# A change to a kernel

A Trainium2 kernel in raw Bass. Each change is traced through the code before it is run; then its result is given, and at the end why.

## The inputs

From the reference program:

~~~python
D_MODEL = 1024
BATCH = 1
SEQ = 2048
DEPTH = 1
PLE_DIM = 256
HEAD_DIM = 64
DIFF_HEADS = 4
DIFF_QK = 2 * HEAD_DIM
DIFF_V = 2 * HEAD_DIM
DIFF_WIDTH = DIFF_HEADS * DIFF_V
DIL_HEADS = 8
DIL_WIDTH = DIL_HEADS * HEAD_DIM
DIL_PATTERNS = ((128, 1), (512, 4), (2048, 16))
MIX_WIDTH = DIFF_WIDTH + DIL_WIDTH
Q_BLOCK = 128
NORM_EPS = 1e-6
MASK_VALUE = -1e30
IN_SPLIT_SIZES = (
    DIFF_HEADS * DIFF_QK,
    DIFF_HEADS * DIFF_QK,
    DIFF_WIDTH,
    DIL_WIDTH,
    DIL_WIDTH,
    DIL_WIDTH,
    MIX_WIDTH,
)
IN_WIDTH = sum(IN_SPLIT_SIZES)
IN_SPLIT_IDX = tuple(int(v) for v in np.cumsum(IN_SPLIT_SIZES)[:-1])
N_MIXERS = 4
EPS = 1e-6
NEG = -1e30
BIG = 1e30
T5_BUCKETS = 32
T5_MAX_DIST = 128
ATTN_HEADS = 16
HEAD_DIM_2 = D_MODEL // ATTN_HEADS
KV_HEADS = 4
GQA = ATTN_HEADS // KV_HEADS
SWA_WINDOW = 128
RWKV_HEAD = 64
RWKV_HEADS = D_MODEL // RWKV_HEAD
RWKV_LORA_W = 64
RWKV_LORA_A = 64
RWKV_GN_EPS = 64e-5
NSA_CMP_LEN = 32
NSA_CMP_STRIDE = 16
LRU_C = 8.0
def setup_inputs(seed=0):
    out = dict(first_inputs(seed))
    for name, value in second_inputs(seed + 1).items():
        if name != "x":
            out[name + "_2"] = value
    return out
def setup_inputs(seed=0):
    import zlib
    import numpy as np
    out = dict(_drawn_inputs(seed))
    spreads = {}
    factors = {'mix_norm_g': 4.568,
     'diff_q_norm_g': 8.0,
     'diff_k_norm_g': 8.0,
     'lambda_q1': 7.343,
     'lambda_k2': 8.0,
     'diff_sub_norm_g': 8.0,
     'dil_q_norm_g': 8.0,
     'dil_k_norm_g': 8.0,
     'ple_norm_g': 200.0,
     'norm_g_2': 6.755,
     'a_sinks_2': 64.0}
    for name, (base, spread) in spreads.items():
        noise = np.random.default_rng([zlib.crc32(name.encode()), seed]).standard_normal(out[name].shape)
        drawn = base * np.exp(spread * noise) if base else spread * noise
        out[name] = __import__('jax').numpy.asarray(drawn.astype(out[name].dtype))
    for name, factor in factors.items():
        out[name] = (out[name] * factor).astype(out[name].dtype)
    return out
~~~

## The kernel

This version passes the check below. Parts that the changes do not touch are left out, as marked.

~~~python
import math
from contextlib import ExitStack
import numpy as np
import concourse.bass as bass
from concourse import mybir
ALU = mybir.AluOpType
ACT = mybir.ActivationFunctionType
F32 = mybir.dt.float32
F32R = mybir.dt.float32r
BF16 = mybir.dt.bfloat16
AX_X = mybir.AxisListType.X
P = 128
S = 2048
# ... lines 14 to 16 left out
HD = 64
# ... lines 18 to 24 left out
GROUP = Q_HEADS // KV_HEADS
# ... lines 26 to 35 left out
    def sb(self, name, shape, dt=F32):
        return self.stack.enter_context(self.nc.sbuf_tensor(f"{self.name}_{name}", shape, dt))
    def banks(self, name, n):
        return self.stack.enter_context(self.nc.psum_tensor(f"{self.name}_{name}", [P, n, BANK], F32))
    def sem(self, name):
        self.counters.append(self.stack.enter_context(self.nc.semaphore(f"{self.name}_{name}")))
        return self.counters[-1]
# ... lines 43 to 49 left out
        first = nums[0]
# ... lines 51 to 58 left out
def constants(nc, ph):
    ident = ph.sb("ident", [P, P])
# ... lines 61 to 63 left out
    return {"ident": ident, "heads2": heads2, "eps": eps, "carry": carry}
def fill_constants(nc, c):
    with Phase(nc, "c") as ph:
# ... lines 67 to 70 left out
        def _(pool):
            pool.memset(c["ident"][:, :], 0.0).then_inc(filled, 1)
# ... lines 73 to 75 left out
            pool.affine_select(out=c["ident"][:, :], in_=c["ident"][:, :], compare_op=ALU.not_equal, fill=1.0,
# ... lines 77 to 84 left out
class InOutputs:
# ... lines 86 to 91 left out
    def store(self, sp, kind, col, k, stage, arrived):
        if kind == "rows":
            sp.dma_start(self.rows_v[2 * col + k // 4][k % 4], stage.rearrange("p (t n) -> p t n", n=P)).then_inc(arrived, 16)
        elif kind == "silu_cols":
            sp.dma_start(self.z_v[2 * (col - 12) + k // 4][:, 4 * (k % 4):4 * (k % 4) + 4],
                         stage.rearrange("p (t n) -> p t n", n=P)).then_inc(arrived, 16)
        else:
            sp.dma_start(self.cols[2 * col + k // 4][:, (k % 4) * BANK:(k % 4 + 1) * BANK], stage)\
# ... lines 100 to 102 left out
class SwaOutputs:
# ... lines 104 to 110 left out
    def store(self, sp, kind, col, k, stage, arrived):
        ct, tiles = k // 4, slice(4 * (k % 4), 4 * (k % 4) + 4)
        if kind == "rows":
            sp.dma_start(self.v_v[ct][k % 4], stage.rearrange("p (t n) -> p t n", n=P)).then_inc(arrived, 16)
        else:
            for part in range(2):
                side, j, half = place_of(2 * (2 * (col - 6) + ct) + part)
                sp.dma_start(self.z_v[4 * side + j][half][:, tiles],
                             stage[part * HD:(part + 1) * HD].rearrange("p (t n) -> p t n", n=P)).then_inc(arrived, 16)
    def store_part(self, eng, kind, col, k, part, stage, arrived):
        ct, tiles = k // 4, slice(4 * (k % 4), 4 * (k % 4) + 4)
        view, first = (self.q_v, 2 * (2 * col + ct)) if kind == "split_scaled" else (self.k_v, 2 * ct)
        for half in range(2):
            eng.dma_start(view[part][first + half][:, tiles],
                          stage[half * HD:(half + 1) * HD].rearrange("p (t n) -> p t n", n=P)).then_inc(arrived, 16)
# ... lines 126 to 176 left out
def first_projection(nc, c, x, gain, w, outputs, next_loads, lasting, qk):
# ... lines 178 to 182 left out
    ROOMS = 4
# ... lines 184 to 222 left out
    side_users = [[final_no(*f) for f in finals if f[2] == side and kind_of(f[0], side) in ("head_norm", "rows")]
                  for side in range(2)]
    def wait_side_bank(eng, n, j):
        users = side_users[j]
        at = users.index(final_no(pair_of(n), final_of(n), j))
        if at >= 1:
            eng.wait_ge(staged[users[at - 1] % ROOMS], users[at - 1] // ROOMS + 1)
# ... lines 230 to 247 left out
    def wait_norm_bank(eng, m):
        users = [k for k in range(m) if norm_bank_no(k) == norm_bank_no(m)]
        if users:
            g, i = users[-1] // QUAD_OUT, users[-1] % QUAD_OUT
            f = final_no(g, i, 0)
            eng.wait_ge(staged[f % ROOMS], f // ROOMS + 1)
# ... lines 254 to 273 left out
    with Phase(nc, "p") as ph:
        ident, heads2, eps = c["ident"], c["heads2"], c["eps"]
# ... lines 276 to 322 left out
        staged = ph.sems("staged", ROOMS)
# ... lines 324 to 353 left out
        def _(sp):
            def store(n):
                g, i = pair_of(n), final_of(n)
                c_half, t_half = side_of(g, i)
                for j in range(2):
                    f = final_no(g, i, j)
                    col, kind = IN_PAIRS[g % len(IN_PAIRS)][j]
                    sp.wait_ge(staged[f % ROOMS], f // ROOMS + 1)
# ... lines 362 to 396 left out
        def _(pool):
            def invert_mean(t):
# ... lines 399 to 402 left out
                pool.tensor_scalar(inv[:, t:t + 1], stat[:, t:t + 1], 1.0 / D, EPS, ALU.mult, ALU.add).then_inc(rooted, 1)
# ... lines 404 to 409 left out
            def sum_s1(g):
                for n in (2, 3):
                    inputs.wait_w(pool, g, n)
                pool.tensor_tensor(inputs.place(2), inputs.place(2), inputs.place(3), ALU.add).then_inc(x_summed, 1)
# ... lines 414 to 464 left out
        def _(act):
# ... lines 466 to 529 left out
            def gate_plain(n):
# ... lines 531 to 533 left out
                act.activation(z[:, r], bank_of(n, 1), ACT.Silu).then_inc(staged[r], 1)
            def gate(n, j):
                r = room_at(n, j)
                act.wait_ge(summed, sums(n, j))
                act.activation(z[:, r], z[:, r], ACT.Silu).then_inc(staged[r], 1)
# ... lines 539 to 557 left out
            def keep_rows(n):
                r = row_at(n)
                act.wait_ge(row_turned, r + 1)
                act.activation(z[:, room_at(n, 1)], aux[:, 1], ACT.Copy).then_inc(staged[room_at(n, 1)], 1)
# ... lines 562 to 655 left out
        def _(dve):
# ... lines 657 to 665 left out
            def square_rows(t):
                inputs.wait_x(dve, t)
                rows = inputs.slot(t).rearrange("p (a n) -> p a n", a=2)
                dve.tensor_tensor_reduce(turn_bank(t), rows, rows, 1.0, 0.0, ALU.mult, ALU.add, stat[:, t:t + 1])\
# ... lines 670 to 704 left out
            def add_parts(n, j):
# ... lines 706 to 721 left out
                dve.tensor_tensor(out, bank_of(n, j), other[:, j], ALU.add).then_inc(summed, 1)
                if form == 5:
                    dve.tensor_tensor(u_a[:, j], bank_of(n, j), u_a[:, j], ALU.add).then_inc(summed, 1)
            def normalise(n):
# ... lines 726 to 733 left out
                dve.scalar_tensor_tensor(out=z[:, r], in0=z[:, r], scalar=g_tab[:, gain_at:gain_at + 1], in1=norm_bank(m),
                                         op0=ALU.mult, op1=ALU.mult).then_inc(staged[r], 1)
# ... lines 736 to 793 left out
        def _(pe):
            def transposes(t):
# ... lines 796 to 799 left out
                for kt in range(KT):
                    mm = pe.transpose(out[:, kt // 4, (kt % 4) * P:(kt % 4 + 1) * P],
                                      inputs.slot(t)[:, kt * P:(kt + 1) * P], ident[:, :])
                mm.then_inc(turned, 1)
            def turn_half(h):
                pe.wait_ge(normed, FIRST_TILES + h // 2 + 1)
                pe.wait_ge(raw_by_dve, FIRST_TILES + h)
                for k in range(4):
                    mm = pe.transpose(aux[:, 0, k * P:(k + 1) * P], half_slot(h)[:, k * P:(k + 1) * P], ident[:, :])
                mm.then_inc(turned, 1)
            def turn_rows(n, j):
                pe.wait_ge(summed, sums(n, j))
                wait_side_bank(pe, n, j)
                for b in range(4):
                    mm = pe.transpose(aux[:, 1, b * P:(b + 1) * P], z[:, room_at(n, j), b * P:(b + 1) * P], ident[:, :])
# ... lines 815 to 821 left out
            def wait_plain(n, j):
# ... lines 823 to 825 left out
                else:
                    pe.wait_ge(staged[r], final_no(0, final_of(n), 1) // ROOMS + 1)
# ... lines 828 to 875 left out
def second_projection(nc, c, inputs, outputs, next_inputs, lasting, sq_sums):
# ... lines 877 to 911 left out
    def wait_low_room(eng, g, i, j):
        before = QUAD_OUT * g + i
# ... lines 914 to 920 left out
        else:
            eng.wait_ge(staged[j], before)
# ... lines 923 to 928 left out
    with Phase(nc, "s") as ph:
        ident = c["ident"]
# ... lines 931 to 962 left out
        staged = ph.sems("staged", 2)
# ... lines 964 to 979 left out
        def _(sp):
            def store(g, i):
                c_half, t_half = SIDE_OF_FINAL[i]
                for j in range(2):
# ... lines 984 to 986 left out
                    sp.wait_ge(staged[j], QUAD_OUT * g + i + 1)
# ... lines 988 to 1003 left out
        def _(pool):
            rest = inv[:, READY:NT]
            pool.tensor_scalar(rest, sq_sums[:, READY:NT], 1.0 / D, EPS, ALU.mult, ALU.add).then_inc(rooted, 1)
# ... lines 1007 to 1018 left out
        def _(act):
# ... lines 1020 to 1062 left out
            def finish(g, i, j):
# ... lines 1064 to 1068 left out
                if kind == "silu_cols":
                    act.activation(out_hi[:, j], out_lo[:, j], ACT.Silu).then_inc(staged[j], 1)
                    if (g, i, j) == (*LAST, 1):
                        c_half, t_half = SIDE_OF_FINAL[i]
                        act.wait_ge(staged[j], QUAD_OUT * g + i + 1)
# ... lines 1074 to 1115 left out
        def _(dve):
# ... lines 1117 to 1120 left out
            def sum_s1(g):
                for n in (2, 3):
                    inputs.wait_w(dve, g, n)
                dve.tensor_tensor(inputs.place(2), inputs.place(2), inputs.place(3), ALU.add).then_inc(x_summed, 1)
# ... lines 1125 to 1176 left out
            def add_parts(n, j):
# ... lines 1178 to 1188 left out
                dve.scalar_tensor_tensor(out=out[:, j], in0=bank_of(n, j), scalar=scale_of(g, j), in1=other[:, j],
                                         op0=ALU.mult, op1=ALU.add).then_inc(summed, 1)
                if form == 5:
                    dve.scalar_tensor_tensor(out=u_a[:, j], in0=bank_of(n, j), scalar=scale_of(g, j), in1=u_a[:, j],
                                             op0=ALU.mult, op1=ALU.add).then_inc(summed, 1)
            def finish(g, i, j):
                if kind_of(g, j) in SPLITS:
                    dve.wait_ge(z_hi_made, hi_no[g, i, j])
                    dve.tensor_tensor(out_lo[:, j].bitcast(F32R), out_lo[:, j], out_hi[:, j], ALU.subtract)\
                       .then_inc(staged[j], 1)
            def keep_rows(g, i, j):
# ... lines 1200 to 1202 left out
                dve.tensor_copy(out_hi[:, j], aux[:, r % 2]).then_inc(staged[j], 1)
# ... lines 1204 to 1260 left out
        def _(pe):
            def transposes(t):
# ... lines 1263 to 1266 left out
                for kt in range(KT):
                    mm = pe.transpose(out[:, kt // 4, (kt % 4) * P:(kt % 4 + 1) * P],
                                      inputs.slot(t)[:, kt * P:(kt + 1) * P], ident[:, :])
                mm.then_inc(turned, 1)
            def turn_rows(g, i, j):
# ... lines 1272 to 1275 left out
                if r >= 2:
                    pe.wait_ge(staged[j], QUAD_OUT * g + i - 1 if i >= 2 else QUAD_OUT * (g - len(SWA_PAIRS)) + i + 3)
                for b in range(4):
                    mm = pe.transpose(aux[:, r % 2, b * P:(b + 1) * P], out_lo[:, j, b * P:(b + 1) * P], ident[:, :])
                mm.then_inc(row_turned, 1)
            for n in range(PRODUCTS):
                g, form = n // FORMS, n % FORMS
                half = g // len(SWA_PAIRS)
                for j in range(2):
# ... lines 1285 to 1303 left out
                    if j == 1 and n >= 2 and (n - 1) % FORMS in FINAL_OF_FORM:
                        for side in range(2):
                            if kind_of((n - 1) // FORMS, side) == "rows":
                                turn_rows((n - 1) // FORMS, FINAL_OF_FORM[(n - 1) % FORMS], side)
# ... lines 1308 to 1337 left out
class DilatedBias:
# ... lines 1339 to 1341 left out
    def __init__(self, ph, carry):
        self.tables = ph.sb("tables", [P, 2, 4, 2 * P], F32R)
        self.own = ph.sb("own", [P, 2, 4, P], F32R)
# ... lines 1345 to 1360 left out
    def fill(self, pool, ident, piece):
        near, tables, own, slopes = self.near[:, 0], self.tables, self.own, self.slopes
# ... lines 1363 to 1368 left out
        elif piece == 1:
            pool.memset(own[:, :].bitcast(F32), 0.0).then_inc(self.made, 1)
            pool.memset(slopes[:, :].bitcast(F32), 0.0).then_inc(self.made, 1)
            pool.wait_ge(self.made, 2)
        elif piece < 6:
            side, half = (piece - 2) // 2, (piece - 2) % 2
            at = slice(side * HD, (side + 1) * HD)
            first = REACH - (half - side) * HD
            pool.tensor_copy(tables[at, half], near[at, first:first + 2 * P].unsqueeze(1).to_broadcast([HD, 4, 2 * P]))\
                .then_inc(self.made, 1)
            for to in (0, 3):
                pool.tensor_copy(own[at, half, to], near[at, first + REACH:first + REACH + P]).then_inc(self.made, 1)
            pool.wait_ge(self.made, 3 * piece - 1)
        else:
# ... lines 1383 to 1387 left out
            side = piece - 6
            at = slice(side * HD, (side + 1) * HD)
            for n in range(self.FACTORS):
                pool.tensor_scalar(slopes[at, n, HD:2 * HD], ident[at, at], 2.0 ** (2 * n - DIL_HEADS + 1 - side), None,
# ... lines 1392 to 1395 left out
def diff_attention(nc, c, inputs, wait_z_stored, lambdas, cols, rows, a_rows, a_sums, a_squares, bias):
# ... lines 1397 to 1403 left out
    with Phase(nc, "d") as ph:
        ident = c["ident"]
# ... lines 1406 to 1448 left out
        valued = ph.sem("valued")
# ... lines 1450 to 1477 left out
        def _(sp):
# ... lines 1479 to 1488 left out
            for m in range(UNITS):
# ... lines 1490 to 1496 left out
                if t == 3 and 1 <= h and h + 1 < DIFF_HEADS:
                    sp.wait_ge(valued, NT * h)
# ... lines 1499 to 1504 left out
        def _(pool):
# ... lines 1506 to 1523 left out
            def add_out(m):
                pool.wait_ge(a_copied, m + 1)
                if m >= 4:
                    pool.wait_ge(a_stored[m % 4], 16 * (m // 4))
                    pool.wait_ge(a_squared, m - 3)
                pool.tensor_tensor(a_out[:, m % 4], a_parts[:, m % 2, 0], a_parts[:, m % 2, 1], ALU.add).then_inc(a_added, 1)
# ... lines 1530 to 1536 left out
            for m in range(UNITS):
                h, t, n = m // NT, m % NT, (m + 7) // 4
                add_out(m)
# ... lines 1540 to 1542 left out
                if h + 1 < DIFF_HEADS:
# ... lines 1544 to 1547 left out
                    if t in FILLED_AT and 3 * h + FILLED_AT.index(t) < bias.PIECES:
                        pool.wait_ge(a_added, m + 1)
                        bias.fill(pool, ident, 3 * h + FILLED_AT.index(t))
        @block.scalar
        def _(act):
# ... lines 1553 to 1569 left out
            def move(m, r):
                group, side = r // 2, r % 2
                act.wait_ge(turned, 2 * m + group + 1)
                if m >= 2 and r == 0:
                    act.wait_ge(valued, m - 1)
                act.activation(w_t[:, m % 2, 8 * group:8 * group + 8, side * HD:(side + 1) * HD],
                               turn[:, side].rearrange("p (b n) -> p b n", n=HD), ACT.Copy).then_inc(moved, 1)
            def copy_out(m):
                act.wait_ge(valued, m + 1)
                if m >= 2:
                    act.wait_ge(a_added, m - 1)
                act.activation(a_parts[:, m % 2], out[:, :, 0:VW], ACT.Copy).then_inc(a_copied, 1)
# ... lines 1582 to 1588 left out
            for m in range(-2, UNITS + 2):
                if m >= 2:
                    copy_out(m - 2)
# ... lines 1592 to 1607 left out
        def _(dve):
            def lambda_sums():
                dve.wait_ge(lam_loaded, 64)
                for n in range(2):
                    dve.tensor_tensor_reduce(lam_in[:, 2 * n], lam_in[:, 2 * n], lam_in[:, 2 * n + 1], 1.0, 0.0,
                                             ALU.mult, ALU.add, lam[:, n:n + 1]).then_inc(lam_step, 1)
            def lambda_of_exps():
# ... lines 1615 to 1617 left out
                dve.tensor_scalar(lam[:, 5:6], lam[:, 4:5], -LAM_INIT, None, ALU.add).then_inc(lam_step, 1)
# ... lines 1619 to 1626 left out
            def bias_and_top(m, s, half):
# ... lines 1628 to 1639 left out
                dve.tensor_tensor_reduce(
                    e[:, m % 3, s, half * HALF:(half + 1) * HALF],
                    score[:, 2 * half:2 * half + 2].rearrange("p a b -> p (a b)"),
                    dist[:, at:at + HALF], 2.0 ** (-2 * (h + 1)), bound, ALU.add, ALU.min,
# ... lines 1644 to 1654 left out
            def mix(m):
                dve.wait_ge(weighed, m + 1)
                dve.scalar_tensor_tensor(out=e[:, m % 3, 0], in0=e[:, m % 3, 1], scalar=ratio[:, m % 2, 1:2],
                                         in1=e[:, m % 3, 0], op0=ALU.mult, op1=ALU.add).then_inc(mixed, 1)
# ... lines 1659 to 1679 left out
        def _(pe):
# ... lines 1681 to 1696 left out
            def transposes(m, group):
                wait_mixed(pe, m, group)
                wait_turn_free(pe, m, group)
                for b in range(8):
                    kt = 8 * group + b
                    for side in range(2):
                        at = slice(side * HD, (side + 1) * HD)
                        mm = pe.transpose(turn[:, side, b * HD:(b + 1) * HD], e[at, m % 3, 0, kt * P:(kt + 1) * P],
                                          ident[at, at])
                mm.then_inc(turned, 1)
            def values(m, first, last):
# ... lines 1708 to 1714 left out
                for kt in range(first, last):
                    if kt == 8:
                        wait_group_moved(pe, m, 1)
                    for side in range(2):
                        at = slice(side * HD, (side + 1) * HD)
                        mm = pe.matmul(out[:, side, 0:VW], w_t[at, m % 2, kt], v[at, h % 2, kt], start=(kt == 0),
                                       stop=(kt == NT - 1))
                if last == NT:
                    mm.then_inc(valued, 1)
# ... lines 1724 to 1730 left out
                    transposes(m, 0)
                if m + 2 < UNITS:
                    scores(m + 2, 1, 0)
                    scores(m + 2, 1, 1)
                if m >= 1:
                    values(m - 1, EARLY, NT)
                if 0 <= m < UNITS:
                    transposes(m, 1)
DILATIONS = (1, 4, 16)
REACH = 64
PAIR_OUT = 2 * HD + 4
def dilated_steps():
    units, chunk = [], 0
    for d in DILATIONS:
        tiles = NT // d
        for cls in range(d):
            for b in range(tiles):
                units.append((d, cls, b, chunk + b))
            chunk += tiles + 1 if tiles > 1 else 1
    return [units[n:n + 2] for n in range(0, len(units), 2)]
def dilated_attention(nc, c, cols, rows, o_parts, bias, w_next, a_sums, a_squares, root):
    PAIRS = DIL_HEADS // 2
    STEPS = dilated_steps()
    SPP = len(STEPS)
    TOTAL = PAIRS * SPP
    WIN = 2 * P
    LEVELS = len(DILATIONS)
    SPL = SPP // LEVELS
    KEYS = (S + 2 * REACH, S + 4 * 2 * REACH, S)
    CHUNKS = (NT + 1, 4 * (NT // 4 + 1), NT)
    V_DMAS = (3, 12, 1)
    SLOTS = 16
    def level_of(n):
        return n % SPP // SPL
    def whole(tensor, d):
        return tensor.rearrange("p (i c) -> p c i", c=d)
    def classes(tensor, d):
        return tensor.rearrange("p (c i) -> p c i", c=d)
    def inner(keys, d):
        return classes(keys, d)[:, :, REACH:REACH + S // d] if d < NT else classes(keys, d)
    def step_of(n):
        return STEPS[n % SPP]
    def bias_of(n, own, half):
        d, _, b, _ = step_of(n)[0]
        if d == NT:
            return bias.own[own, half].rearrange("p a n -> p (a n)")
        first = 0 if b == 0 else 2 if b == NT // d - 2 else 1
        return bias.tables[own, half, first:first + 2].rearrange("p a n -> p (a n)")
    def width(n):
        return P if step_of(n)[0][0] == NT else WIN
    def scores_of(n, j):
        first = j * WIN + (j * P if width(n) == P else 0)
        return slice(first, first + width(n))
    with Phase(nc, "l") as ph:
        ident = c["ident"]
        raw, raw_loaded, slopes = bias.raw, bias.raw_loaded, bias.slopes
        q_hi = [ph.sb(f"q_hi{d}", [P, S], F32R) for d in DILATIONS]
        q_lo = [ph.sb(f"q_lo{d}", [P, S], F32R) for d in DILATIONS]
        k_hi = [ph.sb(f"k_hi{d}", [P, n], F32R) for d, n in zip(DILATIONS, KEYS)]
        k_lo = [ph.sb(f"k_lo{d}", [P, n], F32R) for d, n in zip(DILATIONS, KEYS)]
        v = [ph.sb(f"v{d}", [P, n, 2 * HD]) for d, n in zip(DILATIONS, CHUNKS)]
# ... lines 1792 to 1797 stand in the diff
        out = ph.banks("out", 2)
        v_loaded = ph.sems("v_loaded", LEVELS)
        padded = ph.sem("padded")
        v_padded = ph.sem("v_padded")
        hi_made = ph.sem("hi_made")
        parts_made = ph.sem("parts_made")
        sorted_made = ph.sems("sorted_made", 2)
        root_step = ph.sem("root_step")
        scored = ph.sem("scored")
        top_made = ph.sem("top_made")
        exped = ph.sem("exped")
        turned = ph.sem("turned")
# ... lines 1810 to 1815 stand in the diff
        def turned_to(n, side):
# ... lines 1817 to 1822 stand in the diff
        @block.sync
        def _(sp):
            def load_raw(pair, item):
                sp.wait_ge(parts_made, 2 * pair - 1 + item)
                sp.dma_start(raw[:, item], cols[(BQ, BK)[item] + pair]).then_inc(raw_loaded[item], 16)
            def load_v(pair, level, part):
                d = DILATIONS[level]
                tiles = NT // d
                cls = part // 3
                if pair >= 1:
                    sp.wait_ge(valued, SPP * (pair - 1) + SPL * (level + 1))
                at = BV * P + pair * 2 * HD
                src, dst, arrived = rows[:, at:at + 2 * HD], v[level], v_loaded[level]
                if d == NT:
                    sp.dma_start(dst[:, :], src.rearrange("(i d) n -> i d n", d=NT)).then_inc(arrived, 16)
                    return
                own = src.rearrange("(i d) n -> d i n", d=d)[cls]
                chunk = cls * (tiles + 1)
                if part % 3 == 0:
                    sp.dma_start(dst[REACH:P, chunk], own[0:REACH, :]).then_inc(arrived, 16)
                elif part % 3 == 1:
                    sp.dma_start(dst[:, chunk + 1:chunk + tiles],
                                 own[REACH:REACH + (tiles - 1) * P, :].rearrange("(j p) n -> p j n", p=P))\
                      .then_inc(arrived, 16)
                else:
                    sp.dma_start(dst[0:REACH, chunk + tiles], own[tiles * P - REACH:tiles * P, :])\
                      .then_inc(arrived, 16)
            sp.wait_ge(v_padded, 10)
            for level in range(LEVELS):
                for part in range(V_DMAS[level]):
                    load_v(0, level, part)
            for kt in range(4):
                w_next.load(sp, kt)
            for n in range(TOTAL):
                pair, at = n // SPP, n % SPP
                sp.wait_ge(staged, n + 1)
                for j, (d, cls, b, _) in enumerate(step_of(n)):
                    u = 2 * n + j
                    own = o_parts[DILATIONS.index(d)][:, pair].rearrange("(i d) n -> d i n", d=d)[cls]
                    sp.dma_start(own[b * P:(b + 1) * P, :], stage[:, u % SLOTS]).then_inc(stored[u % SLOTS], 16)
                if pair + 1 < PAIRS:
                    if at in (2, 4):
                        load_raw(pair + 1, at // 2 - 1)
                    if SPL + 1 <= at < SPL + 4:
                        load_v(pair + 1, 0, at - SPL - 1)
                    if at >= 2 * SPL:
                        load_v(pair + 1, 1, at - 2 * SPL)
                elif SPL + 4 <= at < SPL + 8:
                    sp.wait_ge(parts_made, 2 * PAIRS)
                    w_next.load(sp, at - SPL)
                if pair >= 1:
                    if at < 4:
                        load_v(pair, 1, SPL + at)
                    if at == 4:
                        load_v(pair, 2, 0)
            for s in range(SLOTS):
                sp.wait_ge(stored[s], 16 * 2 * TOTAL // SLOTS)
        @block.gpsimd
        def _(pool):
            for level, d in enumerate(DILATIONS[:2]):
                for part in (k_hi[level], k_lo[level]):
                    length = S // d + REACH
                    for edge in (slice(0, REACH), slice(length, length + REACH)):
                        pool.memset(classes(part, d)[:, :, edge].bitcast(F32), 0.0).then_inc(padded, 1)
            def sort_parts(pair, level):
                d = DILATIONS[level]
                pool.wait_ge(parts_made, 2 * pair + 2)
                if pair >= 1:
                    pool.wait_ge(scored, SPP * (pair - 1) + SPL * (level + 1))
                for part, out_part in ((q_hi, classes(q_hi[level], d)), (q_lo, classes(q_lo[level], d)),
                                       (k_hi, inner(k_hi[level], d)), (k_lo, inner(k_lo[level], d))):
                    own = part[0][:, :] if part in (q_hi, q_lo) else part[0][:, REACH:REACH + S]
                    pool.tensor_copy(out_part, whole(own, d)).then_inc(sorted_made[level - 1], 1)
            def root_of_squares():
# ... lines 1897 to 1902 left out
                pool.tensor_tensor(root[:, :, :], root[:, :, :], all_squares, ALU.add).then_inc(root_step, 1)
# ... lines 1904 to 1909 left out
            for pair in range(PAIRS):
# ... lines 1911 to 1918 left out
                        pool.tensor_tensor(lo, raw[:, item], hi.bitcast(F32), ALU.subtract).then_inc(parts_made, 1)
                for level in (1, 2):
                    sort_parts(pair, level)
                if pair == 0:
                    root_of_squares()
        @block.scalar
        def _(act):
            for item in range(2):
                act.wait_ge(raw_loaded[item], 16)
                if item == 1:
                    act.wait_ge(padded, 8)
                hi = (q_hi[0][:, :], k_hi[0][:, REACH:REACH + S])[item]
                act.activation(hi, raw[:, item], ACT.Copy).then_inc(hi_made, 1)
            def exp(u):
                n, j = u // 2, u % 2
                act.wait_ge(top_made, n + 1)
                if n >= 2:
                    act.wait_ge(turned, n - 1)
                for h in range(2):
                    act.activation(e[:, u % 4, h, 0:width(n)], score[:, 2 * (n % 2) + h, scores_of(n, j)], ACT.Exp,
                                   bias=stage[:, u % SLOTS, 2 * HD + h:2 * HD + h + 1],
                                   accum_out=stage[:, u % SLOTS, 2 * HD + 2 + h:2 * HD + 3 + h]).then_inc(exped, 1)
            def move(n, side):
                act.wait_ge(turned, n + 1)
                if n >= 2:
                    act.wait_ge(valued, n - 1)
                act.activation(turned_to(n, side), turned_from(n, side), ACT.Copy).then_inc(moved_act, 1)
            exp(0)
            exp(1)
            for n in range(TOTAL):
                if n + 1 < TOTAL:
                    exp(2 * n + 2)
                    exp(2 * n + 3)
                move(n, 0)
        @block.vector
        def _(dve):
            for level, d in enumerate(DILATIONS[:2]):
                tiles = NT // d
                for cls in range(d):
                    chunk = cls * (tiles + 1)
                    dve.memset(v[level][0:REACH, chunk], 0.0).then_inc(v_padded, 1)
                    dve.memset(v[level][REACH:P, chunk + tiles], 0.0).then_inc(v_padded, 1)
            for item in range(2):
                dve.wait_ge(hi_made, item + 1)
                hi = (q_hi[0][:, :], k_hi[0][:, REACH:REACH + S])[item]
                lo = (q_lo[0][:, :], k_lo[0][:, REACH:REACH + S])[item]
                dve.tensor_tensor(lo, raw[:, item], hi.bitcast(F32), ALU.subtract).then_inc(parts_made, 1)
            def top(n):
                dve.wait_ge(scored, n + 1)
                for u in (2 * n, 2 * n + 1):
                    if u >= SLOTS:
                        dve.wait_ge(stored[u % SLOTS], 16 * (u // SLOTS))
                own = score[:, 2 * (n % 2):2 * (n % 2) + 2]
                if width(n) == P:
                    own = own.rearrange("p h (b n) -> p b h n", n=P)[:, 0:4:3]
                else:
                    own = own.rearrange("p h (u n) -> p u h n", u=2)
                dve.tensor_reduce(stage[:, 2 * n % SLOTS:2 * n % SLOTS + 2, 2 * HD:2 * HD + 2], own, AX_X, ALU.max, negate=True)\
                   .then_inc(top_made, 1)
            def move(n, side):
                dve.wait_ge(turned, n + 1)
# ... lines 1980 to 1999 stand in the diff
                pair, level, banks = n // SPP, level_of(n), 2 * (n % 2)
                if n % SPP == 0:
                    pe.wait_ge(parts_made, 2 * pair + 2)
                elif n % SPL == 0:
                    pe.wait_ge(sorted_made[level - 1], 4 * pair + 4)
                if n == 0:
                    bias.wait_made(pe)
                if n >= 2:
                    pe.wait_ge(exped, 4 * (n - 1))
                for half in range(2):
                    for h in range(2):
                        own = slice(h * HD, (h + 1) * HD)
                        pe.matmul(score[:, banks + h], slopes[own, DIL_HEADS // 2 - 1 - pair + level, (1 - half) * HD:(3 - half) * HD],
                                  bias_of(n, own, half), start=(half == 0), stop=False)
                for n_pass, (q_part, k_part) in enumerate(((q_hi, k_hi), (q_hi, k_lo), (q_lo, k_hi))):
                    for j, (d, cls, b, _) in enumerate(step_of(n)):
                        length = S // d + (2 * REACH if d < NT else 0)
                        for h in range(2):
                            own = slice(h * HD, (h + 1) * HD)
                            q = q_part[level][own, cls * (S // d) + b * P:cls * (S // d) + (b + 1) * P]
                            at = cls * length + b * P if d < NT else cls // 2 * WIN
                            keys = k_part[level][own, at:at + WIN]
                            mm = pe.matmul(score[:, banks + h, j * WIN:(j + 1) * WIN], q, keys, start=False,
                                           stop=(n_pass == 2 and j == 1))
                mm.then_inc(scored, 1)
            def transposes(n):
                pe.wait_ge(exped, 4 * n + 4)
                if n >= 1:
                    wait_moved(pe, n - 1)
                w = width(n) // P
                for j in range(2):
                    for h in range(2):
                        for k in range(w):
                            b = 2 * w * j + w * h + k
                            for side in range(2):
                                at = slice(side * HD, (side + 1) * HD)
                                mm = pe.transpose(turn[:, side, b * HD:(b + 1) * HD],
                                                  e[at, (2 * n + j) % 4, h, k * P:(k + 1) * P], ident[at, at])
                mm.then_inc(turned, 1)
            def values(n):
                pair, level = n // SPP, level_of(n)
                w = width(n) // P
                if n % SPL == 0:
# ... lines 2043 to 2067 stand in the diff
        body(t, t // 2, t % 2, True)
    if between is not None:
        between()
    with eng.Fori(head, NT // 2 - 1) as i:
        body(2 * i, i, 0, True)
        body(2 * i + 1, i, 1, True)
    body(NT - 2, NT // 2 - 1, 0, True)
    body(NT - 1, NT // 2 - 1, 1, False)
def over_quads(eng, body, head=0):
    for t in range(4 * head):
        body(t, t // 2, t % 2, True, t // 4, t % 4)
    with eng.Fori(head, NT // 4 - 1) as turn:
        for slot in range(4):
            body(4 * turn + slot, 2 * turn + slot // 2, slot % 2, True, turn, slot)
    for slot in range(4):
        t = NT - 4 + slot
        body(t, t // 2, t % 2, t + 1 < NT, NT // 4 - 1, slot)
class CarriedWeights:
    def __init__(self, ph, name, matrix, carry):
        self.src = matrix.rearrange("(kt p) n -> kt p n", p=P)
        self.raw = carry
        self.loaded = ph.sem(f"{name}_loaded")
    def load(self, sp, kt):
        sp.dma_start(self.raw[:, kt], self.src[kt]).then_inc(self.loaded, 16)
class SplitWeights:
    def __init__(self, ph, carried, extra=None):
        self.carried = carried
        self.hi = ph.sb("w_hi", [P, KT, D], F32R)
        self.lo = ph.sb("w_lo", [P, KT, D], F32R)
        self.hi_made = ph.sem("w_hi_made")
        self.lo_made = ph.sems("w_lo_made", 2)
    def make_hi(self, act, kts):
        act.wait_ge(self.carried.loaded, 16 * KT)
        for kt in kts:
            act.activation(self.hi[:, kt], self.carried.raw[:, kt], ACT.Copy).then_inc(self.hi_made, 1)
    def make_lo(self, eng, kts):
        for kt in kts:
            which = kt % 2
            eng.wait_ge(self.hi_made, kt + 1)
            eng.tensor_tensor(self.lo[:, kt], self.carried.raw[:, kt], self.hi[:, kt].bitcast(F32), ALU.subtract)\
               .then_inc(self.lo_made[which], 1)
    def wait_made(self, eng, kts):
        eng.wait_ge(self.lo_made[0], (kts + 1) // 2)
        eng.wait_ge(self.lo_made[1], kts // 2)
def three_passes(pe, out, left, right, first, last):
    mm = pe.matmul(out, left[0], right[0], start=first, stop=False)
    mm = pe.matmul(out, left[0], right[1], start=False, stop=False)
    return pe.matmul(out, left[1], right[0], start=False, stop=last)
def merge_and_project(nc, c, x, sub_gain, w_mine, w_next, a_rows, root, o_parts, z1, x2, sq_sums, t5_table, choice,
                      by_distance, tables_out, early):
    PAIRS = DIL_HEADS // 2
    HALF_W = D // 2
    x_t = x.rearrange("(t p) d -> t p d", p=P)
    x2_t = x2.rearrange("(t p) d -> t p d", p=P)
    a_t = a_rows.rearrange("(t p) n -> t p n", p=P)
    o_t = [o.rearrange("(t p) a b -> t p (a b)", p=P) for o in o_parts]
    AHEAD = 3
    with Phase(nc, "m") as ph:
        ident = c["ident"]
        w = SplitWeights(ph, w_mine)
        a = ph.sb("a", [P, AHEAD, HALF_W])
# ... lines 2129 to 2182 left out
        def _(sp):
            def load_in(t):
# ... lines 2185 to 2191 left out
                for n in range(3):
                    sp.dma_start(o[:, par, n], o_t[n][t]).then_inc(arrived, 16)
# ... lines 2194 to 2245 left out
        def _(pool):
            def merge_dilated(t):
# ... lines 2248 to 2251 left out
                pool.tensor_tensor(mine, o_of(t % AHEAD, 0), o_of(t % AHEAD, 1), ALU.add).then_inc(merged, 1)
                pool.wait_ge(merged, 2 * t + 1)
                pool.tensor_tensor(mine, mine, o_of(t % AHEAD, 2), ALU.add).then_inc(merged, 1)
# ... lines 2255 to 2302 left out
        def _(dve):
            def weigh_dilated(t):
# ... lines 2305 to 2317 left out
                dve.tensor_reduce(small[:, 4, 0], small[:, 3].rearrange("p n h -> p h n"), AX_X, ALU.add)\
# ... lines 2319 to 2369 left out
            for t in range(NT):
# ... lines 2371 to 2377 left out
                dve.tensor_tensor(xt[:, t % AHEAD], acc[:, 2 * (t % 2):2 * (t % 2) + 2].rearrange("p a b -> p (a b)"),
                                  xt[:, t % AHEAD], ALU.add).then_inc(added, 1)
# ... lines 2380 to 2382 left out
        def _(pe):
# ... lines 2384 to 2387 left out
            def turn_a(t):
# ... lines 2389 to 2392 left out
                for b in range(4):
                    mm = pe.transpose(turn[:, 0, b * P:(b + 1) * P], ya[:, b * P:(b + 1) * P], ident[:, :])
                mm.then_inc(a_turned, 1)
            def turn_b(t):
                pe.wait_ge(merged, 2 * (t + 1))
                for b in range(4):
                    mm = pe.transpose(turn[:, 1, b * P:(b + 1) * P], yb[:, b * P:(b + 1) * P], ident[:, :])
# ... lines 2400 to 2453 left out
def gate_and_embed(nc, c, sq_sums, w_mine, emb, w_proj, early, x3, sq_sums3, swa_inputs, swa_gain):
# ... lines 2455 to 2458 left out
    with Phase(nc, "g") as ph:
        ident, eps = c["ident"], c["eps"]
# ... lines 2461 to 2529 left out
        def _(pool):
# ... lines 2531 to 2536 left out
            pool.tensor_scalar(first, sq_sums3[:, 0:swa_inputs.READY], 1.0 / D, EPS, ALU.mult, ALU.add).then_inc(next_set, 1)
# ... lines 2538 to 2541 left out
        def _(act):
# ... lines 2543 to 2557 left out
            def body(t, i, par, more):
# ... lines 2559 to 2569 left out
                own = sq_sums3[:, t:t + 1] if isinstance(t, int) else sq_sums3[:, bass.ds(t, 1)]
                act.activation(sig[:, :], new[:, par], ACT.Square, accum_out=own).then_inc(squared, 1)
# ... lines 2572 to 2575 left out
        def _(dve):
# ... lines 2577 to 2599 left out
            def body(t, i, par, more, turn, slot):
# ... lines 2601 to 2618 left out
                dve.tensor_tensor(new[:, par], new[:, par], xt[:, slot], ALU.add).then_inc(added, 1)
# ... lines 2620 to 2622 left out
                if isinstance(t, int) and t == NT - 3:
                    for n in (2, 3):
                        dve.wait_ge(swa_inputs.w_loaded[n], 32)
                    dve.tensor_tensor(swa_inputs.place(2), swa_inputs.place(2), swa_inputs.place(3), ALU.add)\
# ... lines 2627 to 2629 left out
        def _(pe):
            g_hi, g_lo = w.hi, w.lo
            def transposes(t, slot):
                pe.wait_ge(normed, t + 1)
                pe.wait_ge(lo_made, t)
                for k in range(KT + ET):
                    src = h[:, k * P:(k + 1) * P] if k < KT else et[:, slot, (k - KT) * P:(k - KT + 1) * P]
                    mm = pe.transpose(turn[:, k // 4, (k % 4) * P:(k % 4 + 1) * P], src, ident[:, :])
# ... lines 2638 to 2650 left out
            def turn_next(t, point):
                n = next_half(t, point)
                if n is not None:
# ... lines 2654 to 2656 left out
                    for k in range(4):
                        mm = pe.transpose(next_turn[:, 0, k * P:(k + 1) * P], next_half_at(n)[:, k * P:(k + 1) * P], ident[:, :])
# ... lines 2659 to 2682 left out
PAIRS = Q_HEADS // 2
# ... lines 2684 to 2687 left out
E_SLOTS = 4
# ... lines 2689 to 2710 left out
    for use in uses:
# ... lines 2712 to 2725 left out
class WindowInputs:
    SLOTS = 4
    def __init__(self, ph, tables_in, w_out, sinks, carry):
# ... lines 2729 to 2732 left out
        self.w_t = w_out.rearrange("(side half j e) n -> side j half e n", side=2, half=2, j=4)
# ... lines 2734 to 2736 left out
        self.w_loaded = ph.sems("w_out_loaded", self.SLOTS)
    def load_w(self, sp, n):
        for half in range(2):
            sp.dma_start(self.w_raw[half * HD:(half + 1) * HD, n % self.SLOTS], self.w_t[n // 4][n % 4][half])\
              .then_inc(self.w_loaded[n % self.SLOTS], 16)
# ... lines 2742 to 2749 left out
def window_and_project(nc, c, inputs, wait_gates_stored, q2, k2, v2, z2, x3, final_gain, result):
    x_t = x3.rearrange("(t p) d -> t p d", p=P)
    res_t = result.rearrange("(t p) d -> t p d", p=P)
    SLOTS = inputs.SLOTS
# ... lines 2754 to 2757 left out
    with Phase(nc, "w") as ph:
        ident = c["ident"]
# ... lines 2760 to 2770 left out
        e_t = ph.sb("e_t", [P, E_SLOTS, 2, GROUP, P])
# ... lines 2772 to 2807 left out
        valued = ph.sem("valued")
# ... lines 2809 to 2829 left out
        def heads_of(s):
            return e_t[:, s // 2 % E_SLOTS, :, 2 * (s % 2):2 * (s % 2) + 2]
# ... lines 2832 to 2835 left out
        def _(sp):
# ... lines 2837 to 2848 left out
            def load_w(n):
                if n >= SLOTS:
                    sp.wait_ge(w_lo_made, n - SLOTS + 1)
# ... lines 2852 to 2866 left out
            for t in range(NT + 2):
                if t + 2 < NT:
# ... lines 2869 to 2871 left out
                    if t >= 2:
                        sp.wait_ge(valued, 2 * (t - 1))
# ... lines 2874 to 2890 left out
        def _(pool):
# ... lines 2892 to 2896 left out
            def make_w_lo(n):
                pool.wait_ge(w_hi_made, n + 1)
                pool.tensor_tensor(w_lo[:, n], w_raw[:, n % SLOTS], w_hi[:, n].bitcast(F32), ALU.subtract)\
# ... lines 2900 to 2909 left out
            def root(t):
                pool.wait_ge(squared, t + 1)
                pool.tensor_scalar(stat[:, t % 2, 1:2], stat[:, t % 2, 0:1], 1.0 / D, EPS, ALU.mult, ALU.add)\
# ... lines 2913 to 2944 left out
        def _(act):
# ... lines 2946 to 2956 left out
            def move(s):
# ... lines 2958 to 2960 left out
                if s // 2 >= E_SLOTS:
                    act.wait_ge(valued, (s // 2 - E_SLOTS) // 2 + 1)
                src = turn[:, use_no[("e", s)] % 2].rearrange("p (j k n) -> p k j n", j=2, k=2)
                act.activation(heads_of(s)[:, blocks], src[:, blocks], ACT.Copy).then_inc(moved_act, 1)
            def make_w_hi(n):
                act.wait_ge(w_loaded[n % SLOTS], 32 * (n // SLOTS + 1))
                act.activation(w_hi[:, n], w_raw[:, n % SLOTS], ACT.Copy).then_inc(w_hi_made, 1)
# ... lines 2968 to 2995 left out
        def _(dve):
            def bias_and_top(s):
# ... lines 2998 to 3006 left out
                for j in range(2):
                    h = 2 * p + j
                    dve.tensor_tensor_reduce(e_in[:, h, at], score[:, s % 2, j * WIN + at.start:(j + 1) * WIN],
                                             tables[:, h, at], -1.0, less[:, h:h + 1], ALU.add, ALU.min,
                                             neg[:, s % 3, j:j + 1]).then_inc(biased, 1)
            def move(s):
# ... lines 3013 to 3015 left out
                if s // 2 >= E_SLOTS:
                    dve.wait_ge(valued, (s // 2 - E_SLOTS) // 2 + 1)
# ... lines 3018 to 3036 left out
            def norm(m):
# ... lines 3038 to 3045 left out
                dve.wait_ge(valued, m + 1)
# ... lines 3047 to 3049 left out
            def add(t, n):
# ... lines 3051 to 3054 left out
                dve.tensor_tensor(xt[:, t % 2, at], acc[:, n], xt[:, t % 2, at], ALU.add).then_inc(added, 1)
# ... lines 3056 to 3065 left out
            for u in range(-3, STEPS + LATE):
# ... lines 3067 to 3077 left out
                if piece is not None and piece[3]:
                    add(piece[0], piece[1])
# ... lines 3080 to 3082 left out
        def _(pe):
# ... lines 3084 to 3100 left out
            def transposes(s):
# ... lines 3102 to 3106 left out
                for j in range(2):
                    for n in range(first_key(t) // P, 2):
                        mm = pe.transpose(turn[:, use % 2, (2 * j + n) * P:(2 * j + n + 1) * P],
                                          e[:, s % 3, j, n * P:(n + 1) * P], ident[:, :])
                mm.then_inc(turned, 1)
            def values(m):
                t, side = m // 2, m % 2
                if side == 0:
# ... lines 3115 to 3120 left out
                for n in range(first, 2):
                    for half in range(2):
                        group = 2 * side + half
                        mm = pe.matmul(out[half * HD:(half + 1) * HD, m % 2], v[:, (t - 1 + n) % V_RING, group * HD:(group + 1) * HD],
                                       e_t[:, (2 * m + half) % E_SLOTS, n].rearrange("p j n -> p (j n)"),
                                       start=(n == first), stop=(n == 1))
                mm.then_inc(valued, 1)
            def turn_inverse(m):
# ... lines 3129 to 3131 left out
                pe.transpose(turn[0:ROWS, use % 2, 0:P], inv_parts[:, m % 2], ident[:, :]).then_inc(inv_turned, 1)
# ... lines 3133 to 3231 left out
~~~

## The check

Each version is built for the chip and then run in the instruction-level simulator with its race detector on. The run must end, and the outputs must be finite and agree with the reference within bounds. A version can fail by a data race, a semaphore race, a deadlock, NaN or inf, wrong values, a read of memory that it has not written, or a refusal by the build. The simulator fills memory that was never written with NaN and refuses most reads of bytes that still belong to an earlier tile.

## Change 1, to the kernel above

~~~diff
--- before.py
+++ after.py
@@ -1792,6 +1792,7 @@
         half_down = ph.sb("half_down", [P, 1])
         e = ph.sb("e", [P, 4, 2, WIN])
         e_t = ph.sb("e_t", [P, 4, 4, P])
+        o_t = ph.sb("o_t", [P, 2, 2, P])
         stage = ph.sb("stage", [P, SLOTS, PAIR_OUT])
         score = ph.banks("score", 4)
         turn = ph.banks("turn", 2)
@@ -1810,6 +1811,8 @@
         moved_act = ph.sem("moved_act")
         moved_dve = ph.sem("moved_dve")
         valued = ph.sem("valued")
+        o_copied = ph.sem("o_copied")
+        o_turned = ph.sem("o_turned")
         staged = ph.sem("staged")
         stored = ph.sems("stored", SLOTS)
         block = ph.block()
@@ -1817,6 +1820,8 @@
             return e_t[:, 2 * (n % 2):2 * (n % 2) + 2, 0:width(n) // HD, side * HD:(side + 1) * HD]
         def turned_from(n, side):
             return turn[:, side, 0:2 * width(n)].rearrange("p (j b n) -> p j b n", j=2, n=HD)
+        def unit_of(j):
+            return slice(j * P, (j + 1) * P)
         def wait_moved(eng, n):
             eng.wait_ge(moved_act, n + 1)
             eng.wait_ge(moved_dve, n + 1)
@@ -1980,20 +1985,26 @@
                 if n >= 2:
                     dve.wait_ge(valued, n - 1)
                 dve.tensor_copy(turned_to(n, side), turned_from(n, side)).then_inc(moved_dve, 1)
-            def add_out(n):
+            def copy_out(n):
                 dve.wait_ge(valued, n + 1)
-                dve.tensor_reduce(stage[:, 2 * n % SLOTS:2 * n % SLOTS + 2, 0:2 * HD],
-                                  out[:, :, 0:4 * HD].rearrange("p s (u n) -> p u n s", u=2), AX_X, ALU.add)\
-                   .then_inc(staged, 1)
+                if n >= 2:
+                    dve.wait_ge(o_turned, n - 1)
+                dve.tensor_copy(o_t[:, n % 2].rearrange("p u n -> p (u n)"), out[:, 0, 0:2 * P]).then_inc(o_copied, 1)
+            def stage_out(n):
+                dve.wait_ge(o_turned, n + 1)
+                dve.tensor_copy(stage[:, 2 * n % SLOTS:2 * n % SLOTS + 2, 0:2 * HD],
+                                out[:, 1, 0:2 * P].rearrange("p (u n) -> p u n", n=P)).then_inc(staged, 1)
             top(0)
             top(1)
-            for n in range(TOTAL + 1):
+            for n in range(TOTAL + 2):
                 if n < TOTAL:
                     move(n, 1)
                 if n + 2 < TOTAL:
                     top(n + 2)
-                if n >= 1:
-                    add_out(n - 1)
+                if n >= 2:
+                    stage_out(n - 2)
+                if 1 <= n < TOTAL + 1:
+                    copy_out(n - 1)
         @block.tensor
         def _(pe):
             def scores(n):
@@ -2043,25 +2054,32 @@
                     pe.wait_ge(v_loaded[level], 16 * V_DMAS[level] * (pair + 1))
                 wait_moved(pe, n)
                 if n >= 1:
-                    pe.wait_ge(staged, n)
+                    pe.wait_ge(o_copied, n)
                 for j, (d, cls, b, _) in enumerate(step_of(n)):
                     chunk = cls * (NT // d + 1) + b if d < NT else cls
-                    for h in range(2):
-                        for k in range(w):
-                            for side in range(2):
-                                at = slice(side * HD, (side + 1) * HD)
-                                mm = pe.matmul(out[:, side, (2 * j + h) * HD:(2 * j + h + 1) * HD],
-                                               e_t[at, (2 * n + j) % 4, w * h + k],
-                                               v[level][at, chunk + k, h * HD:(h + 1) * HD], start=(k == 0), stop=(k == w - 1))
+                    for k in range(w):
+                        for h in range(2):
+                            own = slice(h * HD, (h + 1) * HD)
+                            mm = pe.matmul(out[own, 0, unit_of(j)], v[level][:, chunk + k, own],
+                                           e_t[:, (2 * n + j) % 4, w * h + k], start=(k == 0), stop=(k == w - 1))
                 mm.then_inc(valued, 1)
+            def turn_out(n):
+                pe.wait_ge(o_copied, n + 1)
+                if n >= 1:
+                    pe.wait_ge(staged, n)
+                for j in range(2):
+                    mm = pe.transpose(out[:, 1, unit_of(j)], o_t[:, n % 2, j], ident[:, :])
+                mm.then_inc(o_turned, 1)
             scores(0)
             scores(1)
-            for n in range(TOTAL + 1):
+            for n in range(TOTAL + 2):
                 if n < TOTAL:
                     transposes(n)
                 if n + 2 < TOTAL:
                     scores(n + 2)
-                if n >= 1:
+                if n >= 2:
+                    turn_out(n - 2)
+                if 1 <= n < TOTAL + 1:
                     values(n - 1)
 def over_tiles(eng, body, head=0, between=None):
     for t in range(2 * head):
~~~

### Trace

1. Hunks in order.
 - Buffers: adds `o_t`, [P, 2, 2, P] fp32, 2048 bytes per partition.
 - Semaphores: adds `o_copied` and `o_turned`.
 - Helper: `unit_of(j)` gives columns j*128 to j*128+127.
 - DVE: `add_out` becomes `copy_out` (out bank 0 to `o_t`) and `stage_out` (out bank 1 to `stage`). The loop runs to TOTAL+2.
 - PE: `values` waits on `o_copied` instead of `staged`, swaps its operands and writes only bank 0. `turn_out` transposes `o_t` into bank 1. The loop runs to TOTAL+2.

2. Space. Growth is 2048 bytes; does it cross the limit? The phase's own allocations are:
 - q parts: 6 x 8192 = 49152.
 - k parts: 2 x (2176+2560+2048) x 4 = 54272.
 - `v`: 53 x 128 x 4 = 27136.
 - `e` and `e_t`: 8192 each.
 - `o_t`: 2048. `stage`: 16 x 132 x 4 = 8448. `half_down`: 4.

 These come to 157444. The lasting bias holds `tables` 8192 and `own` 4096, giving 169732. The size of `carry`, the slopes and the other lasting tensors stand in lines left out, so the full total cannot be formed. The Trainium skill's SBUF page gives about 208 KiB usable, 212992 bytes. If `carry` is the whole [KT, D] fp32 matrix, it adds 32768, giving 202500. `raw` appears to overlay its upper half, since loads 4 to 7 wait for the last `parts_made`. Slopes of six factors by 192 columns would add 4608, giving 207108, and `ident` adds 512: 207620. About 5 KiB would then be left for small statistics. The printed lines show no overflow; a residual doubt remains.

3. Values arithmetic. `transposes` writes `turn[:, side, b * HD:(b + 1) * HD]` from 64 query partitions by 128 keys, so `e_t[key, slot, w*h+k, query]` results, with `side` choosing the query half. The new matmul has stationary `v[:, chunk + k, own]`, [128 keys, 64], and moving `e_t[:, (2 * n + j) % 4, w * h + k]`, [128 keys, 128 queries]. The result is [64, 128] at partitions 0 or 64 of bank 0, the sum over all 128 keys. The old code split keys into two halves across two banks and summed them afterwards; the full contraction replaces that sum.
 At level 2, w = 1, so blocks 0 and 1 are read, and `turned_to` writes 0:width//HD = 0:2. At w = 2 blocks 0 to 3 are read and written. All reads are of written bytes.

4. Are all 128 partitions of `v` written? For d = 1 the first chunk has rows 0:64 from `dve.memset` and 64:128 from DMA; chunks 1 to 15 are whole; chunk 16 has rows 0:64 from DMA and 64:128 from memset. For d = 4 the same holds per class. For d = 16, `dst[:, :]` is whole. SP waits `v_padded` 10 before its loads and PE waits `v_loaded`, so the memsets are ordered too.

5. Accumulation flags. The order for j = 0, w = 2 is k0h0 start, k0h1 start, k1h0, k1h1. Does the h1 start clear h0's open group? h0 covers quadrants 0 and 1, h1 covers 2 and 3. The Trainium skill's PSUM page limits a start's clear to the bank by the written quadrants, so h0's bits survive. The j = 1 start clears bits of the finished j = 0 columns but not their data. Both column tiles use full K, and different column tiles may access one bank on disjoint partitions. Closed.

6. Layout of the turn. After `values`, bank 0 column j*128+q, partition h*64+d, holds unit j. `copy_out` copies 256 columns into `o_t[:, n % 2]` as (u n). `turn_out` yields [query, h*64+d] at bank 1 column block j, and `stage_out` copies it as (u n) into two stage slots, columns 0:128. The old reduction wrote (2*j+h)*HD+d in the same place. Operand rules hold: PE writes only PSUM from fp32 SBUF inputs of full 128 partitions; DVE reads PSUM and writes fp32 SBUF; 256 columns fit in a bank. `ident` is a full [P, P] diagonal, used whole elsewhere.

7. Bank 0 ordering. `values(n)` waits `o_copied` >= n, so copies through n-1 are complete. `copy_out(n)` waits `valued` >= n+1. For n = 0 no prior reader exists; for n = 1 the wait is 1, after `copy_out(0)`. Bank 1: `turn_out(n)` waits `staged` >= n, after `stage_out(n-1)`; `stage_out(n)` waits `o_turned` >= n+1. PE writes one bank while DVE may read the other, which is no collision. Increments ride on the last PE instruction, and the TensorE page states that matmuls complete in program order.

8. `o_t` slots. `copy_out(2)` rewrites slot 0 and waits `o_turned` >= 1, which is `turn_out(0)` complete. `copy_out(3)` waits 2, which is `turn_out(1)`. `turn_out(n)` waits `o_copied` >= n+1 before reading. No race remains.

9. Deadlock? PE trip n runs `transposes(n)`, `scores(n+2)`, `turn_out(n-2)`, `values(n-1)`. DVE trip n runs `move(n,1)`, `top(n+2)`, `stage_out(n-2)`, `copy_out(n-1)`.
 - Trip 1: `values(0)` needs moves of 0; then `copy_out(0)`.
 - Trip 2: `turn_out(0)` needs `o_copied` 1, made at the end of DVE trip 1; `values(1)` needs the same. DVE `stage_out(0)` needs `o_turned` 1, issued before `values(1)`. `copy_out(1)` follows.
 - Trip 50: `turn_out(48)` needs `o_copied` 49 and `staged` 48, both from DVE trip 49; `values(49)` needs `o_copied` 49. DVE `stage_out(48)` then needs `o_turned` 49, and `copy_out(49)` needs `valued` 50 and `o_turned` 48.
 - End: 48 units make 24 steps per pair, TOTAL = 96. Trip 96 runs `turn_out(94)`, `values(95)`, `copy_out(95)`; trip 97 runs `turn_out(95)` and `stage_out(95)`. `staged` reaches 96, which SP needs.

 Every dependency points to an earlier trip or an earlier place in the same trip.

10. Later staging against SP. `top(8)` on DVE trip 6 waits `stored[0]` >= 16, from step 0, staged on DVE trip 2; there is room. SP's level 1 load for pair p ends at at = 3, after `staged` of step 3, while PE needs it at step 8. Level 2 loads at at = 4 and is needed at step 16. Level 0 of the next pair loads at at = 9 to 11. One trip of extra lag does not reach any of these.

11. Lost waits. `values` no longer waits `staged`, whose job was reuse of `out`; `o_copied` and `turn_out`'s wait take that over. `stage_out(n)` writes slots whose previous stores `top(n)` waited for, earlier on DVE. The store still follows exp's accumulators through `exped`, transposes, moves, `values`, copy, turn and `staged`. `valued` still counts once per step, after both units' last matmul, so `act.wait_ge(valued, n - 1)` still frees `e_t`, and SP's `v` reload waits stay sound. Each new semaphore has a single incrementing engine.

12. Weighing. No fault was found. The riskiest access is PE's rewrite of bank 0 in `values(n)` while DVE drains it, closed by `pe.wait_ge(o_copied, n)`. The remaining doubt is SBUF space in unseen lasting tensors. The forecast is a pass.

Verdict before the run: it passes the check (chance of passing: 90 in 100).

### Result

The version passed the check. It also gave the right result on a Trainium2 chip.

## Why change 1 passed

A near version failed with a data race:

~~~text
PsumBankConflict: PSUM bank conflict (core 0): DVE READ(l_out) and the earlier PE WRITE(l_out) both use PSUM bank 7, partitions 0-31, and nothing orders them: the earlier instruction is PE instruction #8875 and engine DVE is only synchronized with PE instructions through #8868.
Prior Instruction I-19703 :  PE Matmult out=[dt.float32@l_out_set+640:[[1024, 64], [1, 128]]] in=[dt.float32@l_e_t_set+1664:[[2048, 128], [1, 128]], dt.float32@l_v1_set+512:[[2176, 128], [1, 64]]] start_tensor_calc=False stop_tensor_calc=True tile_size=(128, 64) tile_position=(0, 0) 
[cut]
~~~

From that version to this one (the hunks that bear on the fault; one other is left out):

~~~diff
--- before.py
+++ after.py
@@ -1993,9 +1990,9 @@
                 if n >= 2:
                     dve.wait_ge(o_turned, n - 1)
-                dve.tensor_copy(o_t[:, n % 2].rearrange("p u n -> p (u n)"), out[:, n % 2, 0:2 * P]).then_inc(o_copied, 1)
+                dve.tensor_copy(o_t[:, n % 2].rearrange("p u n -> p (u n)"), out[:, 0, 0:2 * P]).then_inc(o_copied, 1)
             def stage_out(n):
                 dve.wait_ge(o_turned, n + 1)
-                dve.tensor_copy(stage[:, 2 * n % SLOTS:2 * n % SLOTS + 2, 0:2 * HD].rearrange("p u (h n) -> p u h n", n=HD),
-                                out[:, :, rows_of(n)].rearrange("p h (u n) -> p u h n", n=HD)).then_inc(staged, 1)
+                dve.tensor_copy(stage[:, 2 * n % SLOTS:2 * n % SLOTS + 2, 0:2 * HD],
+                                out[:, 1, 0:2 * P].rearrange("p (u n) -> p u n", n=P)).then_inc(staged, 1)
             top(0)
             top(1)
@@ -2057,6 +2054,6 @@
                     pe.wait_ge(v_loaded[level], 16 * V_DMAS[level] * (pair + 1))
                 wait_moved(pe, n)
-                if n >= 2:
-                    pe.wait_ge(o_copied, n - 1)
+                if n >= 1:
+                    pe.wait_ge(o_copied, n)
                 for j, (d, cls, b, _) in enumerate(step_of(n)):
                     chunk = cls * (NT // d + 1) + b if d < NT else cls
@@ -2064,16 +2061,13 @@
                         for h in range(2):
                             own = slice(h * HD, (h + 1) * HD)
-                            mm = pe.matmul(out[own, n % 2, values_of(n, j)], v[level][:, chunk + k, own],
+                            mm = pe.matmul(out[own, 0, unit_of(j)], v[level][:, chunk + k, own],
                                            e_t[:, (2 * n + j) % 4, w * h + k], start=(k == 0), stop=(k == w - 1))
                 mm.then_inc(valued, 1)
             def turn_out(n):
                 pe.wait_ge(o_copied, n + 1)
-                if n >= 2:
-                    pe.wait_ge(staged, n - 1)
-                first = rows_of(n).start
+                if n >= 1:
+                    pe.wait_ge(staged, n)
                 for j in range(2):
-                    for h in range(2):
-                        own = slice(h * HD, (h + 1) * HD)
-                        mm = pe.transpose(out[:, h, first + j * HD:first + (j + 1) * HD], o_t[own, n % 2, j], ident[own, own])
+                    mm = pe.transpose(out[:, 1, unit_of(j)], o_t[:, n % 2, j], ident[:, :])
                 mm.then_inc(o_turned, 1)
             scores(0)
~~~

The weak spot was PSUM `out`: in one trip PE issues `turn_out(n - 2)` then `values(n - 1)`, while DVE's `stage_out(n - 2)` waits only for `o_turned`, which fires before `values(n - 1)`. So that read and those matmuls may overlap. They are safe because `values` writes only `out[own, 0, unit_of(j)]` and `stage_out` reads only `out[:, 1, 0:2 * P]`. Bank 0 is then guarded by `pe.wait_ge(o_copied, n)`, bank 1 by `pe.wait_ge(staged, n)`.

The near version put `values` in bank `n % 2`, and `stage_out` read both banks (`out[:, :, rows_of(n)]`). The message's PE write at `l_out` +640 is bank 1, column 128: an odd step, j = 1. With `start_tensor_calc=False` and rows 0-63 it is k = 1, h = 0, the seventh of that step's eight matmuls. DVE was synchronized through #8868, seven before #8875: likely `turn_out`'s last transpose. The DVE read is not printed; it is likely `stage_out`, since `copy_out` waits for `valued`. Its columns, `rows_of(n)`, are defined in lines not printed, so whether the bytes overlapped cannot be read here.

The deciding rule, two engines in one bank and quadrant at once, even at different columns, comes from the PSUM skill page and agrees with the message. The near version on a chip: not run.

The trace in hindsight. Step 7 decided it: it separates bank 0 (`values`, `copy_out`) from bank 1 (`turn_out`, `stage_out`) and says PE may write one while DVE reads the other. Step 2 rested on left-out lines for `carry`, the slopes' width and other lasting tensors, with a guessed size; the pass settles that the space fits. The recounts agree: 157444 bytes, TOTAL = 96, `v_padded` 10. Step 12 named the bank 0 rewrite as riskiest; the near run shows the companion risk, `stage_out` beside the next `values`, which step 7 had closed too.

To carry over. When a change lets PE run the next step's matmuls while DVE still drains PSUM, list every bank each side touches and check that each unordered pair uses different banks or quadrants; disjoint columns do not help.
